# A change to a kernel

A Trainium2 kernel in raw Bass. Each change is traced through the code before it is run; then its result is given, and at the end why.

## The inputs

From the reference program:

~~~python
D_MODEL = 1024
BATCH = 1
SEQ = 1024
DEPTH = 2
GRID_W = 64
Q_BLOCK = 128
HEAD_DIM = 64
EPS = 1e-6
ROPE_THETA = 10000.0
A_HEADS = 8
A_KV_HEADS = 2
A_GROUPS = A_HEADS // A_KV_HEADS
A_Q = A_HEADS * HEAD_DIM
A_KV = A_KV_HEADS * HEAD_DIM
A_OUT = A_Q
B_HEADS = 8
B_NOPE = 64
B_ROPE = 32
B_V = 64
B_Q_LORA = 256
B_KV_LORA = 128
B_OUT = B_HEADS * B_V
C_HEADS = 16
C_KV_HEADS = 4
C_GROUPS = C_HEADS // C_KV_HEADS
C_Q = C_HEADS * HEAD_DIM
C_KV = C_KV_HEADS * HEAD_DIM
WINDOW = 128
EVEN_IN = A_Q + 2 * A_KV + A_OUT + B_Q_LORA + B_KV_LORA + B_ROPE + B_OUT
EVEN_MIX = A_OUT + B_OUT
ODD_IN = C_Q + 2 * C_KV + C_Q
ODD_MIX = C_Q
N_EVEN = (DEPTH + 1) // 2
N_ODD = DEPTH // 2
DEPTH_2 = 1
CHUNK = 64
D_MIX = D_MODEL
D_LRU = D_MIX // 2
LRU_BLOCKS = 8
LRU_BLOCK = D_LRU // LRU_BLOCKS
CONV_WIDTH = 4
LRU_C = 8.0
GLA_HEADS = 4
GLA_DV = (D_MIX - D_LRU) // GLA_HEADS
GLA_DK = GLA_DV // 2
GLA_K = GLA_HEADS * GLA_DK
GLA_V = GLA_HEADS * GLA_DV
GATE_RANK = 16
GATE_TAU = 16.0
def setup_inputs(seed=0):
    out = dict(first_inputs(seed))
    for name, value in second_inputs(seed + 1).items():
        if name != "x":
            out[name + "_2"] = value
    return out
def setup_inputs(seed=0):
    import zlib
    import numpy as np
    out = dict(_drawn_inputs(seed))
    spreads = {}
    factors = {'norm_w': 8.0,
     'a_q_norm': 8.0,
     'a_k_norm': 8.0,
     'b_q_lora_norm': 8.0,
     'b_kv_lora_norm': 8.0,
     'c_sink': 8.0,
     'norm1_2': 2.899,
     'lru_ba_2': 36.326,
     'lru_bi_2': 32.542,
     'gla_b_alpha_2': 8.0,
     'gla_norm_2': 6.818,
     'norm2_2': 4.29,
     'final_norm_2': 7.767,
     'conv_b_2': 3.217}
    for name, (base, spread) in spreads.items():
        noise = np.random.default_rng([zlib.crc32(name.encode()), seed]).standard_normal(out[name].shape)
        drawn = base * np.exp(spread * noise) if base else spread * noise
        out[name] = __import__('jax').numpy.asarray(drawn.astype(out[name].dtype))
    for name, factor in factors.items():
        out[name] = (out[name] * factor).astype(out[name].dtype)
    return out
~~~

## The kernel

This version passes the check below. Parts that the changes do not touch are left out, as marked.

~~~python
from contextlib import ExitStack
import numpy as np
import concourse.bass as bass
from concourse import mybir
F32 = mybir.dt.float32
F32R = mybir.dt.float32r
ALU = mybir.AluOpType
ACT = mybir.ActivationFunctionType
AX_X = mybir.AxisListType.X
P = 128
SEQ = 1024
DM = 1024
TT = SEQ // P
DT = DM // P
HALF = 512
# ... lines 16 to 47 left out
    at = angles(tok, B_ROPE)
# ... lines 49 to 56 left out
    at, where = 0, {}
# ... lines 58 to 61 left out
class Signal:
    def __init__(self, sem, known):
        self.sem, self.known, self.n, self.values = sem, known, 0, {}
    def up(self, *key, by=1):
        self.n += by
        self.values[key] = self.n
        return self.sem, by
    def landed(self, *key):
        return self.up(*key, by=16)
    def at(self, *key):
        return self.sem, (1 if self.known is None else self.known[key])
# ... lines 73 to 79 left out
    def up(self, *key):
        return self.chain.up(self.name, *key)
    def at(self, *key):
        return self.chain.at(self.name, *key)
def rows(i, n=P):
    return slice(i * n, (i + 1) * n)
def halves(h):
    return slice(h * HALF, (h + 1) * HALF)
def build(nc, d, where, known):
    pe, act, dve, pool, sp = nc.tensor, nc.scalar, nc.vector, nc.gpsimd, nc.sync
# ... lines 90 to 95 left out
    def place(name, kb, shape, dt=F32):
        return nc.alloc_sbuf_tensor_at(name, shape, dt, offset=BASE + int(kb * 1024))
# ... lines 98 to 100 left out
    ps = ctx.enter_context(nc.psum_tensor("ps", [P, 8, HALF], F32))
    def pair(b, r=slice(0, P)):
        return ps[r, b:b + 2, :].rearrange("p b n -> p (b n)")
    MOD = place("MOD", 0, [P, 48])
# ... lines 105 to 123 left out
    X = place("X", 3, [P, DT, SEQ])
    SQX = place("SQX", 35, [P, 3, SEQ])
    MIX = place("MIX", 79.5, [P, DT, SEQ])
# ... lines 127 to 130 left out
    HH = place("HH", 143.5, [P, DT, SEQ], F32R)
    HL = place("HL", 175.5, [P, DT, SEQ], F32R)
# ... lines 133 to 135 left out
    FIRST = Stage(X, SQX, HH, HL)
# ... lines 137 to 142 left out
    def tile(*args, **more):
        tiles.append(Tile(*args, **more))
        return len(tiles) - 1
    def cols(w, c0, m=P):
        v = w.rearrange("(k p) n -> p k n", p=P)
        return lambda dst: [(dst, v[:, :, c0:c0 + m])]
# ... lines 149 to 156 left out
    w_high, w_low, w_used = signal("w_high"), signal("w_low"), signal("w_used")
    ev_act, ev_dve = signal("ev_act"), signal("ev_dve")
    def evicted(t):
        return (ev_act if tiles[t].gone == "act" else ev_dve).at(t)
    def sp_weights(t):
        if t >= 2:
            sp.wait_ge(*w_low.at(t - 2))
        raw, _, _ = places(t)
        for dst, src in tiles[t].pieces(raw):
            sp.dma_start(dst, src).then_inc(*w_loaded[t % 2].landed(t))
    def act_high(t):
        raw, high, _ = places(t)
        user = t - 2
        while user >= 0 and tiles[user].own:
            user -= 2
        act.wait_ge(*w_loaded[t % 2].at(t))
        if user >= 0:
            act.wait_ge(*w_used.at(user))
        act.activation(high[:, :, :], raw[:, :, :], ACT.Copy).then_inc(*w_high.up(t))
    def pool_low(t):
        raw, high, low = places(t)
        pool.wait_ge(*w_high.at(t))
        pool.tensor_tensor(low[:, :, :], raw[:, :, :], high[:, :, :].bitcast(F32), ALU.subtract).then_inc(*w_low.up(t))
    def pe_feature(t, k, high, low):
        s, w = t % 2, tiles[t]
        _, wh, wl = places(t)
        if k == 0:
            pe.wait_ge(*w_low.at(t))
# ... lines 185 to 187 left out
        terms = ((both, high), (both, low)) if w.stacked else ((wh, high), (wh, low), (wl, high))
        for n, (wt, x) in enumerate(terms):
            for h in range(2):
                last = pe.matmul(ps[0:w.out, 2 * s + h, :], wt[:, k, :], x[:, k, halves(h)],
                                 start=(k == 0 and n == 0), stop=(k == w.kt - 1 and n == len(terms) - 1))
        if k == w.kt - 1:
            last.then_inc(*w_used.up(t))
        return last
    def pe_tile(t, high, low, made=None, beside=None):
        for k in range(tiles[t].kt):
            if made:
                pe.wait_ge(*made(k))
            pe_feature(t, k, high, low)
            if beside:
                beside(k)
    def pe_tile_freeing(t, high, low, freed):
        for k in range(tiles[t].kt):
            last = pe_feature(t, k, high, low)
            if k < tiles[t].kt - 1:
                last.then_inc(*freed.up(k))
    def pe_two_tiles(first, second, high, low, made):
        for k in range(DT - 2):
            pe.wait_ge(*made(k))
            pe_feature(first, k, high, low)
            pe_feature(second, k, high, low)
        for t in (first, second):
            for k in range(DT - 2, DT):
                pe.wait_ge(*made(k))
                pe_feature(t, k, high, low)
    def act_evict(t, dst, func=ACT.Copy, scale=1.0):
        act.wait_ge(*w_used.at(t))
        act.activation(dst, pair(2 * (t % 2), slice(0, tiles[t].out)), func, scale=scale).then_inc(*ev_act.up(t))
    even_in, odd_in, second_in = d["even_w_in"][0], d["odd_w_in"][0], d["w_in_2"][0]
    EVEN_LAT = [tile(cols(even_in, E_CQ + i * P)) for i in range(3)]
    EVEN_V = tile(cols(even_in, E_V))
    EVEN_KR = tile(cols(even_in, E_KR, B_ROPE), m=B_ROPE, gone="dve", stacked=True)
    QK_ORDER = (4, 0, 1, 2, 3)
    EVEN_QK = [tile(cols(even_in, E_Q + i * P)) for i in QK_ORDER]
    EVEN_GATES = [tile(cols(even_in, c0 + i * P)) for i in range(4) for c0 in (E_GA, E_GB)]
    EVEN_PROJ = EVEN_LAT + [EVEN_V, EVEN_KR] + EVEN_QK + EVEN_GATES
    uq = d["b_w_uq"][0].rearrange("(k p) (h e) -> p k h e", p=P, e=B_NOPE + B_ROPE)
    def nope(i):
        def pieces(dst):
            v = dst.rearrange("p k (h e) -> p k h e", h=2)
            return [(v[:, k, :, :], uq[:, k, 2 * i:2 * i + 2, 0:B_NOPE]) for k in range(2)]
        return pieces
    def ropes(i):
        def pieces(dst):
            v = dst.rearrange("p k (h e) -> p k h e", h=4)
            return [(v[:, k, :, :], uq[:, k, 4 * i:4 * i + 4, B_NOPE:]) for k in range(2)]
        return pieces
    B_PARTS = [("n", 0), ("k", 0), ("r", 0), ("r", 1), ("n", 1), ("k", 1), ("n", 2), ("k", 2), ("n", 3), ("k", 3)]
    uk = d["b_w_uk"][0].rearrange("c h e -> c (h e)")
# ... lines 241 to 247 stand in the diff
    S_LRU = [tile(cols(second_in, S_LX + i * P), gone="dve", own=None if i else LRU_FIRST) for i in range(4)]
    S_Z16 = tile(cols(second_in, S_Z, 16), m=16, gone="dve", stacked=True)
    S_KEY = [tile(cols(second_in, S_K + i * P), gone="dve") for i in range(2)]
    S_VAL = [tile(cols(second_in, S_V + i * P), gone="dve") for i in range(4)]
    S_QRY = [tile(cols(second_in, S_Q + i * P), gone="dve") for i in range(2)]
    S_GATES = [tile(cols(second_in, c0 + i * P), gone="dve") for c0 in (S_LG, S_G) for i in range(4)]
    S_OUT = [tile(cols(d["w_out_2"][0], i * P), gone="dve") for i in range(8)]
    def act_two_tiles(first):
        act_high(first)
        act_high(first + 1)
    sq_made, sq_summed = signal("sq_made"), signal("sq_summed")
    tok_summed, ms_made, sr_made, rc_made = signal("tok_summed"), signal("ms_made"), signal("sr_made"), signal("rc_made")
    spread_made, spread_turned = signal("spread_made"), signal("spread_turned")
    def act_square(n, f, buffer=None, gain=1.0, made=sq_made, summed=sq_summed, at=FIRST):
        buffer = buffer or at.sq
        if f >= 2:
            act.wait_ge(*summed.at(n, f - 2))
        act.activation(buffer[:, f % 2, :], at.x[:, f, :], ACT.Square, scale=gain).then_inc(*made.up(n, f))
    def act_last_square(n, h, buffer=None, gain=1.0, made=sq_made, summed=sq_summed, at=FIRST):
        buffer, f = buffer or at.sq, DT - 1
        act.wait_ge(*summed.at(n, f - 2))
        act.activation(buffer[:, f % 2, halves(h)], at.x[:, f, halves(h)], ACT.Square, scale=gain).then_inc(*made.up(n, f, h))
    def dve_add_last_square(n, h, buffer=SQX, made=sq_made, summed=sq_summed):
        f = DT - 1
        dve.wait_ge(*made.at(n, f, h))
        dve.wait_ge(*summed.at(n, f - 1))
        dve.tensor_tensor(buffer[:, 2, halves(h)], buffer[:, 2, halves(h)], buffer[:, f % 2, halves(h)], ALU.add).then_inc(
            *summed.up(n, f, h))
    def dve_no_squares(n, buffer=SQX, summed=sq_summed):
        dve.memset(buffer[:, 2, :], 0.0).then_inc(*summed.up(n, -1))
    def dve_add_square(n, f, buffer=SQX, made=sq_made, summed=sq_summed):
        dve.wait_ge(*made.at(n, f))
        dve.wait_ge(*summed.at(n, f - 1))
        dve.tensor_tensor(buffer[:, 2, :], buffer[:, 2, :], buffer[:, f % 2, :], ALU.add).then_inc(*summed.up(n, f))
    def pe_stay_awake(n, bank):
        for _ in range(n):
            pe.matmul(ps[:, bank, 0:P], IDENT[:, :], IDENT[:, :], start=True, stop=True)
    def pe_token_sums(n, bank, buffer=SQX, summed=sq_summed, by_halves=True):
        if not by_halves:
            pe.wait_ge(*summed.at(n, DT - 1))
        for t in range(TT):
            if by_halves and t % 4 == 0:
                pe.wait_ge(*summed.at(n, DT - 1, t // 4))
            last = pe.matmul(ps[:, bank, t:t + 1], buffer[:, 2, rows(t)], ONEC[:, 0:1], start=True, stop=True)
# ... lines 292 to 299 left out
    def dve_spread(n, rc, at=FIRST, spot=None):
        spot = at.sq[:, 0, :] if spot is None else spot
        dve.wait_ge(*rc_made.at(n))
        for h in range(2):
            dve.tensor_copy(spot[:, halves(h)].rearrange("p (t n) -> p t n", t=4),
                            rc[:, 4 * h:4 * h + 4].unsqueeze(2).to_broadcast([P, 4, P])).then_inc(*spread_made.up(n, h))
    def pe_spread(n, at=FIRST, spot=None, bank=6):
# ... lines 307 to 313 left out
    def dve_normalize(n, gain, shift, turned=None, at=FIRST, plain=None):
        dve.wait_ge(*spread_turned.at(turned or n))
        for f in range(DT + 1):
# ... lines 317 to 323 left out
            if f:
                p = f - 1
                dve.wait_ge(*n_high.at(n, p))
                dve.scalar_tensor_tensor(at.low[:, p, :], T1[:, p % 2, :], shift[:, p:p + 1] if shift is not None else 0.0,
                                         at.high[:, p, :].bitcast(F32), ALU.add, ALU.subtract).then_inc(*n_low.up(n, p))
# ... lines 329 to 337 left out
    m_high, m_low = signal("m_high"), signal("m_low")
    def act_split_mix(n, mix):
        for f in range(DT):
            act.activation(HH[:, f, :], mix(f), ACT.Copy).then_inc(*m_high.up(n, f))
    def dve_split_mix(n, mix):
        for f in range(DT):
            dve.wait_ge(*m_high.at(n, f))
            dve.tensor_tensor(HL[:, f, :], mix(f), HH[:, f, :].bitcast(F32), ALU.subtract).then_inc(*m_low.up(n, f))
    def dve_last_residual(t, gate=None, at=FIRST):
        f = DT - 1
        dve.wait_ge(*w_used.at(t))
        for h in range(2):
            dve.scalar_tensor_tensor(at.x[:, f, halves(h)], ps[:, 2 * (t % 2) + h, :], gate[:, f:f + 1] if gate is not None else 1.0,
                                     at.x[:, f, halves(h)], ALU.mult, ALU.add).then_inc(*(ev_dve.up(t) if h else ev_dve.up(t, 0)))
    def dve_residual(t, f, gate=None, at=FIRST):
        dve.wait_ge(*w_used.at(t))
        dve.scalar_tensor_tensor(at.x[:, f, :], pair(2 * (t % 2)), gate[:, f:f + 1] if gate is not None else 1.0, at.x[:, f, :],
                                 ALU.mult, ALU.add).then_inc(*ev_dve.up(t))
    def act_out_tiles(ts, n, more=None, at=FIRST):
        for f, t in enumerate(ts):
            if f + 1 < DT:
                act_high(t + 1)
            if f == DT - 1:
                break
            act.wait_ge(*ev_dve.at(t))
            act_square(n, f, at=at)
            if more:
                more(f)
        for h in range(2):
            act.wait_ge(*(ev_dve.at(t) if h else ev_dve.at(t, 0)))
            act_last_square(n, h, at=at)
            if more:
                more(DT - 1, h)
# ... lines 371 to 383 left out
    for pack, columns, of in ((PACKA, COLA, rows_a), (PACKB, COLB, rows_b)):
        r0 = 0
        for name, src, n in of:
# ... lines 387 to 405 left out
    def sp_mod_rows(n):
# ... lines 407 to 409 left out
        sp.dma_start(MKW[:, n % 2, :], d["ada_w"][layer, rows(k), part * DM:(part + 1) * DM]).then_inc(*mk_loaded[n % 2].landed(n))
# ... lines 411 to 428 left out
    def dve_mod_part(m):
# ... lines 430 to 432 left out
        dve.tensor_tensor(MOD[:, c], ps[:, 6, 0:DT], col["ada_b"][:, c], ALU.add).then_inc(*mod_made.up("part", m))
# ... lines 434 to 441 left out
    def sp_start():
        sp.dma_start(IDENT[:, :], const("ident")).then_inc(*ident_in.landed())
# ... lines 444 to 447 left out
        for i, (dst, src) in enumerate(packs):
            sp.dma_start(dst, src).then_inc(*packs_in.landed(i))
        for k in range(DT):
            if k >= 4:
                sp.wait_ge(*awk_used.at(k - 4))
            sp.dma_start(AWK[:, k % 4, :], d["ada_w"][0, rows(k), 0:2 * DM]).then_inc(*awk_loaded[k % 4].landed(k))
# ... lines 454 to 477 left out
    def act_start():
# ... lines 479 to 487 left out
        for f in range(DT):
            act.wait_ge(*x_turned.at(f))
            act.activation(X[:, f, :], pair(2 * (f % 2)), ACT.Copy).then_inc(*x_copied.up(f))
# ... lines 491 to 503 left out
    def dve_scaled(f):
        dve.wait_ge(*x_copied.at(f))
        dve.tensor_tensor(XN[:, f, :], X[:, f, :], pair(6), ALU.mult).then_inc(*xn_made.up(f))
    def dve_start():
# ... lines 508 to 531 left out
        dve.tensor_tensor(MOD[:, 0:16], ps[:, 4, 0:16], col["ada_b"][:, 0:16], ALU.add).then_inc(*mod_made.up(0, "sum", "first"))
        dve.wait_ge(*mod_made.at(0, "sum", "first"))
        dve_mod_gain(0)
    def dve_modulate():
        for f in range(DT + 1):
# ... lines 537 to 542 left out
            if f:
                p = f - 1
                dve.wait_ge(*n_high.at(0, p))
                dve.tensor_tensor(HL[:, p, :], T1[:, p % 2, :], HH[:, p, :].bitcast(F32), ALU.subtract).then_inc(
# ... lines 547 to 571 left out
    CQH, CQL = place("CQH", 35, [P, 2, SEQ], F32R), place("CQL", 15, [P, 2, SEQ], F32R)
    CKH, CKL = place("CKH", 23, [P, 1, SEQ], F32R), place("CKL", 27, [P, 1, SEQ], F32R)
# ... lines 574 to 590 left out
    def sp_swap(r, src, dst, parts, width=16):
# ... lines 592 to 651 left out
    def dve_rope_add(r, dst, cos, sin, rows_=slice(0, P)):
# ... lines 653 to 866 left out
    QN, KN, QR = place("QN", 143.5, [P, 4, SEQ]), place("KN", 159.5, [P, 4, SEQ]), place("QR", 175.5, [P, 2, SEQ])
# ... lines 868 to 888 left out
    def act_query(D, h, piece):
# ... lines 890 to 896 left out
        else:
            src, at = QR[rows(h % 4, 32), h // 4, :], rope_parts_of(h)[piece - 3]
# ... lines 899 to 904 left out
    def rest_query(eng, D, h, piece):
# ... lines 906 to 911 left out
        elif piece == 2:
            eng.wait_ge(*k_high.at(g, h))
            eng.tensor_tensor(D.KS[h % 2][HD - base:2 * HD - base, :], KN[base:base + HD, h // 2, :],
                              D.KS[h % 2][base:base + HD, :].bitcast(F32), ALU.subtract).then_inc(*k_low.up(g, h))
        else:
            src, parts = QR[rows(h % 4, 32), h // 4, :], rope_parts_of(h)
            at = parts[piece - 1]
            eng.wait_ge(*r_high.at(g, h, 1))
            eng.tensor_tensor(D.QRS[h % 2][at:at + 32, :], src, D.QRS[h % 2][parts[0]:parts[0] + 32, :].bitcast(F32),
                              ALU.subtract).then_inc(*r_low.up(g, h, piece - 3))
    def pool_values(D, h):
# ... lines 923 to 929 left out
        pool.tensor_tensor(v[:, :, HD:P], D.values(h), v[:, :, 0:HD].bitcast(F32), ALU.subtract).then_inc(*v_low.up(g, h))
# ... lines 931 to 978 left out
    def dve_dense(D):
        g = D.tag
        for s in range(N + 6):
# ... lines 982 to 985 left out
            if 2 <= s < N + 2:
# ... lines 987 to 989 left out
                for j in range(2):
                    dve.wait_ge(*h_out.at(g, p, j))
                    at = (slice(0, P), slice(4 * j, 4 * j + 4), rows(p % 2))
                    dve.tensor_tensor(D.PTL[p // 2 % 2][at], ps[:, 4 + j, :].rearrange("p (k n) -> p k n", k=4),
                                      D.PTH[p // 2 % 2][at].bitcast(F32), ALU.subtract).then_inc(*l_out.up(g, p, j))
# ... lines 995 to 1099 left out
    def dve_a_key(g):
        dve.wait_ge(*k_high.at("A", g))
        dve.tensor_tensor(A.KS[g][rows(1 - g, HD), :], QKA[rows(g, HD), 4, :], A.KS[g][rows(g, HD), :].bitcast(F32),
                          ALU.subtract).then_inc(*first_lows[1].up("A", g))
# ... lines 1104 to 1116 left out
    def pool_attention_a():
        pool.wait_ge(*va_copied.at())
        pool.wait_ge(*w_used.at(EVEN_PROJ[-1]))
        def beside(s):
            if s in (18, 20):
# ... lines 1122 to 1124 left out
                pool.wait_ge(*w_low.at(t))
            elif s == 22:
                pool.wait_ge(*uv_high.at())
                pool_in_turn()
                pool.tensor_tensor(UVL[:, :], UV[:, :], UVH[:, :].bitcast(F32), ALU.subtract).then_inc(*uv_low.up())
# ... lines 1130 to 1134 left out
    def sp_b_proj():
        for t in B_PROJ[:2]:
            sp_weights(t)
        sp.wait_ge(*w_used.at(EVEN_PROJ[-1]))
        sp.dma_start(UV[:, :], d["b_w_uv"][0].rearrange("c h e -> c (h e)")).then_inc(*uv_in.landed())
# ... lines 1140 to 1153 left out
    def pe_b_proj():
        pe.wait_ge(*e_done.at("A", N - 1))
        pe.wait_ge(*uv_low.at())
        for i, t in enumerate(B_PROJ):
            high, low = (CKH, CKL) if B_PARTS[i][0] == "k" else (CQH, CQL)
# ... lines 1159 to 1162 left out
    def act_b_proj():
        for i, t in enumerate(B_PROJ):
            part, n = B_PARTS[i]
            if 1 <= i < len(B_PROJ) - 1:
                act_high(t + 1)
# ... lines 1168 to 1189 left out
    def pool_b_proj():
        pool_in_turn()
        for t in B_PROJ[2:]:
            pool_low(t)
    def dve_b_proj():
        for r in range(2):
            g, dst = BG[:, (r + 1) % 2, :], QR[:, r, :]
            dve.wait_ge(*swap_landed(B_ROT + r, P))
            dve.tensor_tensor(BT2[:, r, :], BT2[:, r, :], SINB[:, :], ALU.mult).then_inc(*rope_parts.up(f"B{r}", 0))
            dve.tensor_tensor(g, g, COSB[:, :], ALU.mult).then_inc(*rope_parts.up(f"B{r}", 1))
            dve.wait_ge(*rope_parts.at(f"B{r}", 1))
            dve.tensor_tensor(dst, BT2[:, r, :], g, ALU.add).then_inc(*rope_added.up(f"B{r}"))
            if r == 0:
                rest_query(dve, B, 0, 0)
                rest_query(dve, B, 0, 1)
        for piece in (3, 4, 2):
            rest_query(dve, B, 0, piece)
    def act_attention_b():
        def beside(s):
            if s == 16:
                act_high(EVEN_OUT[0])
        act_dense(B, beside)
    def dve_attention_b():
        dve_dense(B)
    def pe_attention_b():
        pe.wait_ge(*vb_copied.at(TT - 1))
        pe_dense(B, [evicted(t) for t in B_PROJ[-2:]])
    def pool_attention_b():
        pool.wait_ge(*vb_copied.at(TT - 1))
        pool.wait_ge(*w_used.at(B_PROJ[-1]))
        def beside(s):
            if s == 18:
                pool_in_turn()
# ... lines 1223 to 1266 stand in the diff
    QC, KC = place("QC", 3, [P, DT, SEQ]), place("KC", 35, [P, 2, SEQ])
    VC, VFC = place("VC", 43, [P, TT, C_KV * HD]), place("VFC", 51, [P, 2, SEQ])
    vc_turned, vc_copied = signal("vc_turned"), signal("vc_copied")
    soft = signal("soft")
    GATE67 = place("GATE67", 103.5, [P, 26, SEQ])
    def mix_of(f):
# ... lines 1273 to 1280 stand in the diff
              SEVEN: ((0, 1), (1, 1), ALU.subtract), SIX: ((1, 0), (0, 0), ALU.subtract)}
    O_PLAIN = {THREE: (0, 0), FOUR: (1, 1)}
    O_SHARES = {ONE: ((0, 0, 1), (1, 1, 1)), TWO: ((1, 0, 1), (1, 1, -1)), THREE: ((0, 1, 1), (1, 1, 1)),
                FOUR: ((0, 0, 1), (1, 0, 1)), FIVE: ((0, 1, 1), (0, 0, -1)), SIX: ((1, 1, 1),), SEVEN: ((0, 0, 1),)}
    EARLY, LATE = ODD_KV[2] % 2, ODD_KV[3] % 2
    O_RAW = place("O_RAW", 79.5, [P, DT, SEQ])
    O_HIGH = place("O_HIGH", 79.5, [P, DT, SEQ], F32R)
    O_S3, O_S3R = place("O_S3", 59, [P, 2, DT // 2, HALF], F32R), place("O_S3R", 67, [P, DT // 2, HALF])
    O_W = [[place("O_W00", 111.5, [P, DT, P]), place("O_W01", 115.5, [P, DT, P])],
           [place("O_W10", 127.5 + 4 * LATE, [P, DT, P]), place("O_W11", 135.5 + 4 * LATE, [P, DT, P])]]
    O_SLOT = (119.5, 123.5, 127.5 + 4 * EARLY, 135.5 + 4 * EARLY)
    O_WH = [place(f"O_WH{i}", kb, [P, DT // 2, P], F32R) for i, kb in enumerate(O_SLOT)]
    O_WL = [place(f"O_WL{i}", kb + 2, [P, DT // 2, P], F32R) for i, kb in enumerate(O_SLOT)]
    O_WS = [place(f"O_WS{i}", kb + 2, [P, DT // 2, P]) for i, kb in enumerate(O_SLOT)]
    GST = place("GST", 51, [P, 2, SEQ])
    O_RSUM = {THREE: O_S3R[:, :, :], SIX: O_RAW[:, K1, T_2], FOUR: O_RAW[:, K2, T_1], ONE: O_RAW[:, K2, T_2], SEVEN: O_RAW[:, K1, T_1]}
    O_X = {THREE: (O_S3[:, 0], O_S3[:, 1]), FIVE: (HH[:, K2, T_2], HL[:, K2, T_2]), TWO: (HH[:, K1, T_1], HL[:, K1, T_1]),
           SIX: (HH[:, K1, T_2], HL[:, K1, T_2]), FOUR: (HH[:, K2, T_1], HL[:, K2, T_1]),
           SEVEN: (O_HIGH[:, K1, T_2], O_HIGH[:, K1, T_1]), ONE: (O_HIGH[:, K2, T_1], O_HIGH[:, K2, T_2])}
    ow_in, od_used = [signal("od_w_in0"), signal("od_w_in1")], signal("od_used")
    od_wsum, od_wlow = signal("od_pool").steps("wsum", "wlow")
    od_raw, od_high, od_whigh, od_copied, gate_made = signal("od_act").steps("raw", "high", "whigh", "copied", "gate")
    od_sum, od_low, od_added = signal("od_dve").steps("sum", "low", "added")
    gates_out = [signal("gates_out0"), signal("gates_out1")]
    gates_in = [signal(f"gates_in{i}") for i in range(C_KV)]
    def od_step(j, o):
        return O_STEPS.index((j, o))
    def od_end(j):
        return len(O_ORDER[j]) * (j + 1) - 1
    def od_sharers(j, g, n):
        return [o for o in O_ORDER[j] if any(share[:2] == (g, n) for share in O_SHARES[o])]
    def od_moved(j, o, g, n):
        return (od_copied if od_sharers(j, g, n)[0] == o else od_added).at(j, o, g, n)
    def od_whole(j, g, n):
        return od_moved(j, od_sharers(j, g, n)[-1], g, n)
    def od_out(j, g, n):
        return GST[:, g, halves(n)] if j < C_KV else QC[:, 2 * (j - C_KV) + g, halves(n)]
    def od_block(j, g, c):
        return O_W[j % 2][g][:, (K1, K2)[c], :]
    def sp_odd_pair(j):
        if j >= 2:
            sp.wait_ge(*od_wlow.at(od_end(j - 2)))
        elif j == 1:
            sp.wait_ge(*w_used.at(ODD_KV[3]))
        else:
            sp.wait_ge(*n_low.at(1, DT - 1))
            sp.wait_ge(*od_raw.at(DT - 1))
        c0 = O_G + 2 * P * j if j < C_KV else O_Q + 2 * P * (j - C_KV)
        for g in range(2):
            for dst, src in cols(odd_in, c0 + g * P)(O_W[j % 2][g][:, :, :]):
                sp.dma_start(dst, src).then_inc(*ow_in[j % 2].landed(j, g))
    def sp_gates_out(j):
        for g in range(2):
            sp.wait_ge(*gate_made.at(j, g))
            sp.dma_start(d["gates"][:, 2 * j + g, :], GST[:, g, :]).then_inc(*gates_out[g].landed(j))
    def sp_gates_in():
        for f in range(8):
            if f == 0:
                sp.wait_ge(*od_used.at(od_step(NB - 1, SEVEN)))
                for g in range(2):
                    sp.wait_ge(*gates_out[g].at(C_KV - 1))
            elif f == 4:
                sp.wait_ge(*od_used.at(od_step(NB - 1, ONE)))
            elif f == 7:
                sp.wait_ge(*od_used.at(od_end(NB - 1)))
            sp.dma_start(mix_of(f), d["gates"][:, f, :]).then_inc(*gates_in[f // 2].landed(f))
# ... lines 1347 to 1353 stand in the diff
        sp.dma_start(SLOPE[:, :], const("slopes")).then_inc(*c_tables.landed(1))
        sp.dma_start(SINK[:, :], d["c_sink"][0:1, :].to_broadcast([P, C_HEADS])).then_inc(*c_tables.landed(2))
        for j in range(NB):
            sp_odd_pair(j)
            if 2 <= j < 2 + C_KV:
                sp_gates_out(j - 2)
        sp_gates_in()
    def pe_odd_free(q):
        j, o = O_STEPS[q]
        for g, n, _ in O_SHARES[o]:
            pe.wait_ge(*od_moved(j, o, g, n))
    def pe_odd_product(q):
        j, o = O_STEPS[q]
        bank = q % 8
        pe.wait_ge(*od_wlow.at(q))
        if q >= 8:
            pe_odd_free(q - 8)
        elif bank < 4:
            pe.wait_ge(*evicted(ODD_KV[2 + (bank // 2 != EARLY)]))
        else:
            pe.wait_ge(*vc_copied.at(bank // 2 - 2))
        high, low = O_X[o]
        for k in range(DT // 2):
            if j == 0 and o in O_RSUM and k % 2 == 0:
                pe.wait_ge(*od_low.at(o, k // 2))
            for m, (w, x) in enumerate(((O_WH, high), (O_WH, low), (O_WL, high))):
                last = pe.matmul(ps[:, bank, :], w[q % ORING][:, k, :], x[:, k, :], start=(k == 0 and m == 0),
                                 stop=(k == DT // 2 - 1 and m == 2))
        last.then_inc(*od_used.up(q))
    def pe_odd_proj():
        pe_two_tiles(ODD_KV[0], ODD_KV[1], HH, HL, lambda k: n_low.at(1, k))
        pe_tile(ODD_KV[2], HH, HL)
        pe_tile(ODD_KV[3], HH, HL)
        for q in range(len(O_STEPS)):
            pe_odd_product(q)
            if q < 2:
                pe.wait_ge(*ev_act.at(ODD_KV[2 + q]))
# ... lines 1391 to 1393 left out
    def act_odd_high(o):
        for i in range(2):
            act.wait_ge(*od_sum.at(o, i))
            if o == THREE:
                act.wait_ge(*w_used.at(ODD_KV[0]))
            elif o in (SIX, FOUR):
                act.wait_ge(*w_used.at(ODD_KV[3]))
            else:
                act.wait_ge(*od_low.at(SIX if o == SEVEN else FOUR, i))
            c = slice(2 * i, 2 * i + 2)
            act.activation(O_X[o][0][:, c, :], O_RSUM[o][:, c, :], ACT.Copy).then_inc(*od_high.up(o, i))
    def act_odd_weight(q):
        j, o = O_STEPS[q]
        if o in O_SUMS:
            act.wait_ge(*od_wsum.at(q))
            src = O_WS[q % ORING][:, :, :]
        else:
            act.wait_ge(*ow_in[j % 2].at(j, 1))
            if q >= ORING:
                act.wait_ge(*od_used.at(q - ORING))
            else:
                act.wait_ge(*w_used.at(ODD_KV[2]))
                act.wait_ge(*w_low.at(ODD_KV[3]))
            src = od_block(j, *O_PLAIN[o])
        act.activation(O_WH[q % ORING][:, :, :], src, ACT.Copy).then_inc(*od_whigh.up(q))
    def act_odd_copies(q):
        j, o = O_STEPS[q]
        act.wait_ge(*od_used.at(q))
        for g, n, sign in O_SHARES[o]:
            if od_sharers(j, g, n)[0] == o:
# ... lines 1424 to 1429 left out
                act.activation(od_out(j, g, n), ps[:, q % 8, :], ACT.Copy, scale=float(sign)).then_inc(*od_copied.up(j, o, g, n))
# ... lines 1431 to 1435 left out
    def act_odd_proj():
        act_two_tiles(ODD_KV[0])
        def plain(f):
            act.activation(O_RAW[:, f, :], T1[:, f % 2, :], ACT.Identity, bias=MOD[:, 24 + f:25 + f]).then_inc(*od_raw.up(f))
# ... lines 1440 to 1471 left out
    def pool_odd_sum(q):
# ... lines 1473 to 1476 left out
        pool.wait_ge(*ow_in[j % 2].at(j, 1))
        if q >= ORING:
            pool.wait_ge(*od_used.at(q - ORING))
        else:
            pool.wait_ge(*w_used.at(ODD_KV[2]))
            pool.wait_ge(*w_low.at(ODD_KV[3]))
        pool.tensor_tensor(O_WS[q % ORING][:, :, :], od_block(j, *a), od_block(j, *b), op).then_inc(*od_wsum.up(q))
    def pool_odd_low(q):
        j, o = O_STEPS[q]
        pool.wait_ge(*od_whigh.at(q))
        src = O_WS[q % ORING][:, :, :] if o in O_SUMS else od_block(j, *O_PLAIN[o])
        pool.tensor_tensor(O_WL[q % ORING][:, :, :], src, O_WH[q % ORING][:, :, :].bitcast(F32),
                           ALU.subtract).then_inc(*od_wlow.up(q))
    def pool_odd_proj():
# ... lines 1491 to 1497 left out
        pool.wait_ge(*od_wlow.at(od_end(NB - 1)))
# ... lines 1499 to 1502 left out
    def dve_odd_sum(o):
        for i in range(2):
            c, e = slice(2 * i, 2 * i + 2), slice(DT // 2 + 2 * i, DT // 2 + 2 * i + 2)
            r11, r12, r21, r22 = O_RAW[:, c, T_1], O_RAW[:, c, T_2], O_RAW[:, e, T_1], O_RAW[:, e, T_2]
            if o == THREE:
                dve.wait_ge(*od_raw.at(DT // 2 + 2 * i + 1))
                dve.wait_ge(*w_used.at(ODD_KV[0]))
                a, b, op = r12, r22, ALU.subtract
            elif o == SIX:
                dve.wait_ge(*od_sum.at(THREE, i))
# ... lines 1513 to 1515 left out
            elif o == ONE:
                dve.wait_ge(*od_sum.at(THREE, i))
                a, b, op = r11, r22, ALU.add
            else:
                for before in (SIX, FOUR, ONE):
                    dve.wait_ge(*od_sum.at(before, i))
                a, b, op = r21, r22, ALU.add
            dve.tensor_tensor(O_RSUM[o][:, c, :], a, b, op).then_inc(*od_sum.up(o, i))
    def dve_odd_low(o):
        for i in range(2):
            c = slice(2 * i, 2 * i + 2)
            dve.wait_ge(*od_high.at(o, i))
            dve.tensor_tensor(O_X[o][1][:, c, :], O_RSUM[o][:, c, :], O_X[o][0][:, c, :].bitcast(F32),
                              ALU.subtract).then_inc(*od_low.up(o, i))
    def dve_odd_adds(q):
        j, o = O_STEPS[q]
        for g, n, sign in O_SHARES[o]:
            sharers = od_sharers(j, g, n)
            i = sharers.index(o)
            if i:
                dve.wait_ge(*od_used.at(q))
                for share in O_SHARES[o]:
                    if od_sharers(j, *share[:2])[0] == o:
                        dve.wait_ge(*od_copied.at(j, o, *share[:2]))
                dve.wait_ge(*od_moved(j, sharers[i - 1], g, n))
                dve.tensor_tensor(od_out(j, g, n), od_out(j, g, n), ps[:, q % 8, :],
                                  ALU.add if sign > 0 else ALU.subtract).then_inc(*od_added.up(j, o, g, n))
# ... lines 1543 to 1592 left out
    def dve_first_query(t):
        dve.wait_ge(*c_query_high.at(t))
        dve.tensor_tensor(C_QL[:, t, :], QC[:, t, :], C_QH[t][:, :].bitcast(F32), ALU.subtract).then_inc(*c_query_low0.up(t))
    def dve_first_keys(r):
        dve.wait_ge(*c_key_high.at(0, r))
        dve.tensor_tensor(C_KL[0][rows(r, HD), :], KC[0:HD, 0, :], C_KH[0:HD, 0, :].bitcast(F32),
                          ALU.subtract).then_inc(*c_key_low0.up(0, r))
    NG = C_KV * TT
    NU = 2 * NG
    C_KH, C_QL = place("C_KH", 59, [P, C_KV, SEQ], F32R), place("C_QL", 3, [P, DT, SEQ], F32R)
    C_KL = [place(f"C_KL{i}", kb, [P, SEQ], F32R) for i, kb in enumerate((107.5, 149.75, 153.75, 157.75))]
    C_QH = [place(f"C_QH{i}", kb, [P, SEQ], F32R) for i, kb in enumerate((51, 55, 161.75, 165.75))]
    C_VS = place("C_VS", 169.75, [P, 2, TT, P], F32R)
    C_PTH, C_PTL = place("C_PTH", 177.75, [P, 2, 3, 4, P], F32R), place("C_PTL", 189.75, [P, 2, 3, 4, P], F32R)
# ... lines 1607 to 1629 left out
    def pe_c_scores(u):
        g, p = u // 2, u % 2
        i, n = g // TT, g % TT
        lo, hi, _ = window(n)
# ... lines 1634 to 1638 left out
        high, low = C_QH[t % 4], C_QL[:, t, :]
# ... lines 1640 to 1647 left out
    def pe_c_turn(u):
        p = u % 2
        lo, hi, _ = window(u // 2 % TT)
# ... lines 1651 to 1665 left out
    def pe_c_values(g):
        i, n = g // TT, g % TT
        lo, hi, _ = window(n)
# ... lines 1669 to 1679 left out
        last = len(O_STEPS)
# ... lines 1681 to 1712 left out
    def of_pair(u, pt):
        lo, hi, _ = window(u // 2 % TT)
# ... lines 1715 to 1717 left out
    def dve_c_low(u):
        low, turned = of_pair(u, C_PTL)
        high, _ = of_pair(u, C_PTH)
# ... lines 1721 to 1737 left out
    def dve_c_add(g):
# ... lines 1739 to 1741 left out
        for e in range(2):
            high, low = (x.rearrange("p (t e n) -> p e t n", t=2, e=2)[:, e]
# ... lines 1744 to 1780 left out
    def act_c_raise(u, j):
        g, hd = u // 2, 2 * (u % 2) + j
        lo, hi, _ = window(g % TT)
# ... lines 1784 to 1789 left out
    def act_c_high(u):
        high, turned = of_pair(u, C_PTH)
# ... lines 1792 to 1977 left out
    VT, SS, VG = place("VT", 3, [P, TT, GLA_V]), place("SS", 19, [P, 2, NCH, P]), place("VG", 19, [P, 4, SEQ])
    ZT, INS, LA0 = place("ZT", 35, [P, SEQ]), place("INS", 39, [P, SEQ]), place("LA0", 43, [P, SEQ])
    BD, LX, QG = place("BD", 47, [P, 4, 2, P]), place("LX", 51, [P, 2, SEQ + 3]), place("QG", 51, [P, 2, SEQ])
    CV, RG, INV, AG, E2 = (place(n, 59.25 + 4 * i, [P, SEQ]) for i, n in enumerate(("CV", "RG", "INV", "AG", "E2")))
    IG = place("IG", 103.5, [P, SEQ])
    GATE = place("GATE", 71.25, [P, 2, SEQ])
# ... lines 1984 to 1989 left out
    Q_SCALE = (GLA_K // GLA_HEADS) ** -0.5
# ... lines 1991 to 2230 left out
    def dve_evict_scaled(j):
        t = S_PROJ[j]
        dst, scale = (GATE[:, j % 2, :], 1.0) if j >= 13 else (QG[:, j - 11, :], Q_SCALE) if j >= 11 else (VG[:, j - 7, :], 1.0) \
# ... lines 2234 to 2295 left out
    def dve_state(c):
        for f in range(2):
            bank = 4 + 2 * (c % 2) + f
# ... lines 2299 to 2397 left out
        act_out_tiles(S_OUT, 3, more, at=LAST)
# ... lines 2399 to 2414 left out
        dve_last_residual(t, at=LAST)
# ... lines 2416 to 2420 left out
    NPAIR, NPROD, RING, HK, NPLAIN = D_FF // P, 7, 6, DT // 2, 2
# ... lines 2422 to 2425 left out
    WSR = place("WSR", 95, [P, RING, HK, P])
# ... lines 2427 to 2488 left out
    def act_weight_high(j, o):
        q = at_use(j, o)
        if is_sum(j, o):
            act.wait_ge(*ws_sum.at(q))
            src = WSR[:, q % RING, :, :]
        else:
# ... lines 2495 to 2497 left out
            src = w_block(*plain_block(j, o))
        act.activation(WSH[:, q % RING, :, :], src, ACT.Copy).then_inc(*ws_high.up(q))
    def pool_weight_low(j, o):
        q = at_use(j, o)
        src = WSR[:, q % RING, :, :] if is_sum(j, o) else w_block(*plain_block(j, o))
# ... lines 2503 to 2637 left out
        for i, dst in enumerate({M3: (CG[:, N2], CU[:, N2]), M5: (CG[:, N1],), M2: (CU[:, N1],)}[o]):
# ... lines 2639 to 2731 left out
    def dve_add(j, name, after, dst, a, b, op=ALU.add, copied=None, waits=()):
# ... lines 2733 to 2738 left out
    def dve_after(j, o):
        bank = [ps[:, b, :] for b in range(4)]
# ... lines 2741 to 2945 left out
def kernel(**inputs):
# ... lines 2947 to 2958 left out
    _, known = program(None)
    nc, _ = program(known)
    r = run_bass_kernel_spmd(nc, [{f"in_{name}": a for name, a in arrays.items()}], core_ids=[0])
    return r.results[0]["out_x"]
~~~

## The check

Each version is built for the chip and then run in the instruction-level simulator with its race detector on. The run must end, and the outputs must be finite and agree with the reference within bounds. A version can fail by a data race, a semaphore race, a deadlock, NaN or inf, wrong values, a read of memory that it has not written, or a refusal by the build. The simulator fills memory that was never written with NaN and refuses most reads of bytes that still belong to an earlier tile. The race detector takes semaphore waits and drains, with what follows from them, as order. Queue order serves between TensorE's matmuls and transposes, except in the row-tile case below; on another engine it does not order a compute instruction's write after an earlier compute instruction's read, whatever the distance. It also counts as data races, when nothing orders them, two engines on one PSUM bank and 32-partition quadrant, reads included; two matmuls from different row tiles of one tiling mode into one bank and quadrant; and two Pool instructions in which different Q7 cores both read or both write the same 16 partitions, the cores being counted from each operand's start partition. A wait on an engine's compute instruction covers its earlier compute instructions. Most reads of SBUF or PSUM bytes last written under another tensor's name are refused, padding included.

## Change 1, to the kernel above

~~~diff
--- before.py
+++ after.py
@@ -241,7 +241,7 @@
     B_PROJ = [tile(cols(uk, i * P), kt=1) if part == "k" else tile((nope if part == "n" else ropes)(i), kt=2)
               for part, i in B_PARTS]
     EVEN_FIRST, ODD_FIRST = own_places("EVEN_FIRST", 111.5, 115.5, 63), own_places("ODD_FIRST", 35, 39, 47)
-    EVEN_OUT = [tile(cols(d["even_w_out"][0], i * P), gone="dve", own=None if i else EVEN_FIRST) for i in range(8)]
+    EVEN_OUT = [tile(cols(d["even_w_out"][0], i * P), gone="dve", own=None if i else EVEN_FIRST) for i in range(2)]
     KEYS_FIRST, LRU_FIRST = own_places("KEYS_FIRST", 59, 63, 67), own_places("LRU_FIRST", 67.25, 71.25, 75.25)
     ODD_KV = [tile(cols(odd_in, O_K + i * P), own=None if i else KEYS_FIRST) for i in range(4)]
     ODD_OUT = [tile(cols(d["odd_w_out"][0], i * P), gone="dve", own=None if i else ODD_FIRST) for i in range(8)]
@@ -1223,44 +1223,232 @@
                 pool_low(EVEN_OUT[0])
                 pool.wait_ge(*w_low.at(EVEN_OUT[0]))
         pool_dense(B, beside)
+    ONE, TWO, THREE, FOUR, FIVE, SIX, SEVEN = range(1, 8)
+    ORING, K1, K2, T_1, T_2 = 4, slice(0, DT // 2), slice(DT // 2, DT), halves(0), halves(1)
+    E_PAIRS = ((2, 3), (4, 5), (7, 6))
+    E_ORDER = [(THREE, FIVE, TWO, SIX, FOUR, SEVEN, ONE)] * 2 + [(THREE, FIVE, TWO, SIX, FOUR, ONE, SEVEN)]
+    E_STEPS = [(j, o) for j in range(len(E_PAIRS)) for o in E_ORDER[j]]
+    NE = len(E_STEPS)
+    SLOT_0, SLOT_1 = (EVEN_OUT[1] + 1) % 2, EVEN_OUT[1] % 2
+    E_W = [[place("E_W00", 119.5 + 4 * SLOT_0, [P, DT, P]), place("E_W01", 111.5, [P, DT, P])],
+           [place("E_W10", 127.5 + 4 * SLOT_1, [P, DT, P]), place("E_W11", 135.5 + 4 * SLOT_1, [P, DT, P])]]
+    E_SLOT = (127.5 + 4 * SLOT_0, 135.5 + 4 * SLOT_0, 115.5, 119.5 + 4 * SLOT_1)
+    E_WH = [place(f"E_WH{i}", kb, [P, DT // 2, P], F32R) for i, kb in enumerate(E_SLOT)]
+    E_WL = [place(f"E_WL{i}", kb + 2, [P, DT // 2, P], F32R) for i, kb in enumerate(E_SLOT)]
+    E_WS = [place(f"E_WS{i}", kb + 2, [P, DT // 2, P]) for i, kb in enumerate(E_SLOT)]
+    E_S3, E_S3R = place("E_S3", 47, [P, 2, DT // 2, HALF], F32R), place("E_S3R", 55, [P, DT // 2, HALF])
+    NGATE = place("NGATE", 1.875, [P, DT])
+    def e_bank(q):
+        return (q + 4) % 8
+    def e_end(j):
+        return 7 * (j + 1) - 1
+    def e_block(j, g, c):
+        return E_W[j % 2][g][:, (K1, K2)[c], :]
+    def e_operand(o):
+        return (E_S3[:, 0], E_S3[:, 1]) if o == THREE else O_X[o]
+    def e_raw_sum(o):
+        return {THREE: E_S3R[:, :, :], SIX: MIX[:, K1, T_2], FOUR: MIX[:, K2, T_1], ONE: MIX[:, K2, T_2], SEVEN: MIX[:, K1, T_1]}[o]
+    def e_shares(q):
+        j, o = E_STEPS[q]
+        return [(j, o, g, n) for g, n, _ in O_SHARES[o]]
+    def e_last(j, g, n):
+        return [o for o in E_ORDER[j] if any(share[:2] == (g, n) for share in O_SHARES[o])][-1]
+    def sp_even_pair(j):
+        if j == 2:
+            sp.wait_ge(*od_wlow.at("e", e_end(0)))
+        elif j == 1:
+            sp.wait_ge(*w_used.at(EVEN_OUT[1]))
+        else:
+            sp.wait_ge(*w_low.at(EVEN_OUT[0]))
+        for g, f in enumerate(E_PAIRS[j]):
+            for dst, src in cols(d["even_w_out"][0], f * P)(E_W[j % 2][g][:, :, :]):
+                sp.dma_start(dst, src).then_inc(*ow_in[j % 2].landed("e", j, g))
     def sp_even_out():
         sp.wait_ge(*rope_added.at("B1"))
         sp_weights(EVEN_OUT[0])
         sp.wait_ge(*mixed.at("B", N // 2 - 1))
         sp_weights(EVEN_OUT[1])
+        sp_even_pair(0)
         sp.dma_start(X[:, :, :], d["spill"]).then_inc(*x_back.landed(0))
-        for t in EVEN_OUT[2:]:
-            sp_weights(t)
+        sp_even_pair(1)
+        sp_even_pair(2)
+    def pe_even_product(q):
+        j, o = E_STEPS[q]
+        bank = e_bank(q)
+        pe.wait_ge(*od_wlow.at("e", q))
+        if q >= 8:
+            for share in e_shares(q - 8):
+                pe.wait_ge(*od_added.at("e", *share))
+        elif bank < 4:
+            pe.wait_ge(*ev_dve.at(EVEN_OUT[0] if bank // 2 == EVEN_OUT[0] % 2 else EVEN_OUT[1]))
+        high, low = e_operand(o)
+        for k in range(DT // 2):
+            if j == 0 and o in O_RSUM and k % 2 == 0:
+                pe.wait_ge(*od_low.at("e", o, k // 2))
+            for m, (w, x) in enumerate(((E_WH, high), (E_WH, low), (E_WL, high))):
+                last = pe.matmul(ps[:, bank, :], w[q % ORING][:, k, :], x[:, k, :], start=(k == 0 and m == 0),
+                                 stop=(k == DT // 2 - 1 and m == 2))
+        last.then_inc(*od_used.up("e", q))
     def pe_even_out():
         pe.wait_ge(*e_done.at("B", N - 1))
         pe_stay_awake(14, 2 * (EVEN_OUT[0] % 2))
-        for f, t in enumerate(EVEN_OUT):
-            pe_tile(t, HH, HL, made=(lambda k: m_low.at(0, k)) if f == 0 else None)
-        pe_stay_awake(8, 4)
+        pe_tile(EVEN_OUT[0], HH, HL, made=lambda k: m_low.at(0, k))
+        pe_tile(EVEN_OUT[1], HH, HL)
+        for q in range(NE):
+            pe_even_product(q)
+        for share in e_shares(NE - 8):
+            pe.wait_ge(*od_added.at("e", *share))
+        pe_stay_awake(8, e_bank(NE))
         pe_token_sums(1, 4)
         pe_stay_awake(5, 5)
         pe_spread(1)
         pe_stay_awake(13, 0)
+    def act_even_sum_high(o):
+        for i in range(2):
+            act.wait_ge(*od_sum.at("e", o, i))
+            if o in (SIX, FOUR):
+                act.wait_ge(*w_used.at(EVEN_OUT[1]))
+            elif o != THREE:
+                act.wait_ge(*od_low.at("e", SIX if o == SEVEN else FOUR, i))
+            c = slice(2 * i, 2 * i + 2)
+            act.activation(e_operand(o)[0][:, c, :], e_raw_sum(o)[:, c, :], ACT.Copy).then_inc(*od_high.up("e", o, i))
+    def act_even_weight(q):
+        j, o = E_STEPS[q]
+        if o in O_SUMS:
+            act.wait_ge(*od_wsum.at("e", q))
+            src = E_WS[q % ORING][:, :, :]
+        else:
+            act.wait_ge(*ow_in[j % 2].at("e", j, 1))
+            if q >= ORING:
+                act.wait_ge(*od_used.at("e", q - ORING))
+            src = e_block(j, *O_PLAIN[o])
+        act.activation(E_WH[q % ORING][:, :, :], src, ACT.Copy).then_inc(*od_whigh.up("e", q))
+    def act_even_squares(q):
+        j, o = E_STEPS[q]
+        if j < 2 and o == E_ORDER[j][-1]:
+            for g, f in enumerate(E_PAIRS[j]):
+                for n in range(2):
+                    act.wait_ge(*od_added.at("e", j, e_last(j, g, n), g, n))
+                act_square(1, f)
+        elif j == 2 and o == ONE:
+            for n in range(2):
+                act.wait_ge(*od_added.at("e", j, e_last(j, 1, n), 1, n))
+            act_square(1, DT - 2)
+        elif j == 2 and o == SEVEN:
+            for n in (1, 0):
+                act.wait_ge(*od_added.at("e", j, e_last(j, 0, n), 0, n))
+                act_last_square(1, n)
     def act_even_out():
         act.wait_ge(*mixed.at("B", N // 2 - 1))
         act_split_mix(0, lambda f: MIX[:, f, :])
-        act_out_tiles(EVEN_OUT, 1)
+        act_high(EVEN_OUT[1])
+        act_even_weight(0)
+        act_even_weight(1)
+        act_even_sum_high(THREE)
+        act_even_weight(2)
+        act_even_sum_high(SIX)
+        act_even_sum_high(FOUR)
+        for f, t in enumerate(EVEN_OUT):
+            act.wait_ge(*ev_dve.at(t))
+            act_square(1, f)
+        act_even_sum_high(SEVEN)
+        act_even_sum_high(ONE)
+        for q in range(NE):
+            if q + ORING - 1 < NE:
+                act_even_weight(q + ORING - 1)
+            act_even_squares(q)
         act_root(1)
+    def pool_even_sum(q):
+        j, o = E_STEPS[q]
+        if o not in O_SUMS:
+            return
+        a, b, op = O_SUMS[o]
+        pool.wait_ge(*ow_in[j % 2].at("e", j, 1))
+        if q >= ORING:
+            pool.wait_ge(*od_used.at("e", q - ORING))
+        elif q == 2:
+            pool.wait_ge(*w_used.at(EVEN_OUT[0]))
+        elif q == 3:
+            pool.wait_ge(*w_low.at(EVEN_OUT[1]))
+        pool.tensor_tensor(E_WS[q % ORING][:, :, :], e_block(j, *a), e_block(j, *b), op).then_inc(*od_wsum.up("e", q))
+    def pool_even_low(q):
+        j, o = E_STEPS[q]
+        pool.wait_ge(*od_whigh.at("e", q))
+        src = E_WS[q % ORING][:, :, :] if o in O_SUMS else e_block(j, *O_PLAIN[o])
+        pool.tensor_tensor(E_WL[q % ORING][:, :, :], src, E_WH[q % ORING][:, :, :].bitcast(F32),
+                           ALU.subtract).then_inc(*od_wlow.up("e", q))
     def pool_even_out():
         pool_in_turn()
-        for t in EVEN_OUT[1:]:
-            pool_low(t)
+        pool_low(EVEN_OUT[1])
+        pool_even_sum(0)
+        for q in range(NE):
+            if q + 1 < NE:
+                pool_even_sum(q + 1)
+            pool_even_low(q)
+    def dve_even_sum(o):
+        for i in range(2):
+            c, e = slice(2 * i, 2 * i + 2), slice(DT // 2 + 2 * i, DT // 2 + 2 * i + 2)
+            r11, r12, r21, r22 = MIX[:, c, T_1], MIX[:, c, T_2], MIX[:, e, T_1], MIX[:, e, T_2]
+            if o in (SIX, ONE):
+                dve.wait_ge(*od_sum.at("e", THREE, i))
+            elif o == SEVEN:
+                for before in (SIX, FOUR, ONE):
+                    dve.wait_ge(*od_sum.at("e", before, i))
+            a, b, op = {THREE: (r12, r22, ALU.subtract), SIX: (r11, r12, ALU.add), FOUR: (r21, r11, ALU.subtract),
+                        ONE: (r11, r22, ALU.add), SEVEN: (r21, r22, ALU.add)}[o]
+            dve.tensor_tensor(e_raw_sum(o)[:, c, :], a, b, op).then_inc(*od_sum.up("e", o, i))
+    def dve_even_low(o):
+        for i in range(2):
+            c = slice(2 * i, 2 * i + 2)
+            dve.wait_ge(*od_high.at("e", o, i))
+            dve.tensor_tensor(e_operand(o)[1][:, c, :], e_raw_sum(o)[:, c, :], e_operand(o)[0][:, c, :].bitcast(F32),
+                              ALU.subtract).then_inc(*od_low.up("e", o, i))
+    def dve_even_adds(q):
+        j, o = E_STEPS[q]
+        dve.wait_ge(*od_used.at("e", q))
+        for g, n, sign in O_SHARES[o]:
+            f = E_PAIRS[j][g]
+            sharers = [p for p in E_ORDER[j] if any(share[:2] == (g, n) for share in O_SHARES[p])]
+            i = sharers.index(o)
+            if i:
+                dve.wait_ge(*od_added.at("e", j, sharers[i - 1], g, n))
+            gate = MOD[:, 16 + f:17 + f] if sign > 0 else NGATE[:, f:f + 1]
+            dve.scalar_tensor_tensor(X[:, f, halves(n)], ps[:, e_bank(q), :], gate, X[:, f, halves(n)], ALU.mult,
+                                     ALU.add).then_inc(*od_added.up("e", j, o, g, n))
+    def dve_even_squares(q):
+        j, o = E_STEPS[q]
+        if j and o == E_ORDER[j][2]:
+            for f in E_PAIRS[j - 1]:
+                dve_add_square(1, f)
+        elif j == 2 and o == SEVEN:
+            dve_add_square(1, DT - 2)
+            for n in (1, 0):
+                dve_add_last_square(1, n)
     def dve_even_out():
         dve.wait_ge(*mixed.at("B", N // 2 - 1))
+        dve.tensor_scalar(NGATE[:, :], MOD[:, 16:24], -1.0, None, ALU.mult).then_inc(*od_sum.up("gate"))
         dve_split_mix(0, lambda f: MIX[:, f, :])
+        dve_even_sum(THREE)
+        dve_even_low(THREE)
+        dve_even_sum(SIX)
+        dve_even_sum(FOUR)
+        dve_even_low(SIX)
+        dve_even_low(FOUR)
         dve_no_squares(1)
         dve.wait_ge(*x_back.at(0))
-        for f, t in enumerate(EVEN_OUT[:-1]):
+        for f, t in enumerate(EVEN_OUT):
             dve_residual(t, f, MOD[:, 16:24])
-            dve_add_square(1, f)
-        dve_last_residual(EVEN_OUT[-1], MOD[:, 16:24])
-        for h in range(2):
-            dve_add_last_square(1, h)
+        dve_even_sum(ONE)
+        dve_even_sum(SEVEN)
+        dve_even_low(SEVEN)
+        dve_even_low(ONE)
+        dve.wait_ge(*od_sum.at("gate"))
+        for q in range(NE):
+            dve_even_adds(q)
+            if q == 1:
+                for f in range(2):
+                    dve_add_square(1, f)
+            dve_even_squares(q)
         dve.wait_ge(*tok_summed.at(1))
         dve_inverse_root(1, ps[:, 4, 0:TT], RC)
         dve_spread(1, RC)
@@ -1273,8 +1461,7 @@
         return GATE67[:, 25 * (f - 6), :] if f >= 6 else MIX[:, f, :]
     def mix_pair(i, n):
         return GATE67[:, 0:26:25, rows(n)] if i == C_KV - 1 else MIX[:, 2 * i:2 * i + 2, rows(n)]
-    NB, ORING, K1, K2, T_1, T_2 = 8, 4, slice(0, DT // 2), slice(DT // 2, DT), halves(0), halves(1)
-    ONE, TWO, THREE, FOUR, FIVE, SIX, SEVEN = range(1, 8)
+    NB = 8
     O_ORDER = [(THREE, FIVE, TWO, SIX, FOUR, SEVEN, ONE)] * (NB - 1) + [(SEVEN, ONE, THREE, FIVE, TWO, SIX, FOUR)]
     O_STEPS = [(j, o) for j in range(NB) for o in O_ORDER[j]]
     O_SUMS = {FIVE: ((0, 0), (0, 1), ALU.add), TWO: ((1, 0), (1, 1), ALU.add), ONE: ((0, 0), (1, 1), ALU.add),
@@ -1347,7 +1534,7 @@
     def sp_odd_proj():
         for t in ODD_KV[:3]:
             sp_weights(t)
-        sp.wait_ge(*ev_dve.at(EVEN_OUT[-1]))
+        sp.wait_ge(*od_added.at("e", 2, SEVEN, 0, 0))
         sp.dma_start(d["spill"], X[:, :, :]).then_inc(*x_spilled.landed(1))
         sp_weights(ODD_KV[3])
         sp.dma_start(AWAY[:, :], const("away")).then_inc(*c_tables.landed(0))
~~~

### Trace

1. The diff in order.
 - `EVEN_OUT` shrinks from 8 tiles to 2, so every later tile number drops by six.
 - New block: `E_W`, `E_WH`/`E_WL`/`E_WS`, `E_S3` at 47, `E_S3R` at 55, `NGATE` at 1.875, and `sp_even_pair` on `ow_in`.
 - `pe_even_product` uses banks `(q + 4) % 8`. The ACT, Pool and DVE parts use `od_*` with an "e" key.
 - `ORING`, `K1` and the product names move earlier, and `NB = 8` stays.
 - `sp_odd_proj` waits on `od_added.at("e", 2, SEVEN, 0, 0)` before the spill. The loop `for t in ODD_KV[:3]: sp_weights(t)` above it is unchanged.

2. Names. `O_SUMS`, `O_SHARES`, `O_X`, `ow_in` and `od_*` are assigned later in `build`. The new functions read them only when called, and the new block's own top-level statements need only names set in it or before it. This closes if the calls follow all definitions; the calls themselves are left out.

3. Map in KiB. `MIX` is 79.5 to 111.5. `EVEN_FIRST` is 111.5, 115.5, 63. The waits in the new code fit the order raw, high, low: 111.5 is reused after `w_low`, 115.5 after `w_used`. The ordinary slots fit raw 119.5+4s, high 127.5+4s, low 135.5+4s. Ring slot 0 is 127.5+4*SLOT_0, slot 1 is 135.5+4*SLOT_0, slot 2 is 115.5, and slot 3 is 119.5+4*SLOT_1, the raw place of `EVEN_OUT[1]`. `E_WH` takes 4*128*4 = 2 KiB, and `E_WL` and `E_WS` share the next 2 KiB.

4. First uses of the ring. q=2 waits `w_used.at(EVEN_OUT[0])` and q=3 waits `w_low.at(EVEN_OUT[1])`, both on Pool. ACT inherits each through `od_wsum`, because TWO and SIX are in `O_SUMS`. `E_W10` and `E_W11` wait `w_used.at(EVEN_OUT[1])`. Entry to the ring closes.

5. `E_S3` holds 2*4*512*4 = 16 KiB, 47 to 63, and `E_S3R` holds 8 KiB, 55 to 63. The low half of THREE is therefore written over its raw sum by the same subtract, element on element. ACT has already read that sum, since `od_high` is waited for. The overlap with itself closes. PE reads `E_S3[:, 1]` at q=0, q=7 and q=14.

6. Can the engines lock? ACT makes weight 0 and weight 1, `sum_high(THREE)`, then weight 2. Pool runs sum 0, sum 1, low 0, sum 2, low 1, and sum 2 needs only `EVEN_OUT[0]` finished. At q=6 ACT has already issued weight 9, then squares features 2 and 3, which need `summed` 0 and 1. DVE adds those at its q=1. DVE's own wait for features 2 and 3 comes at q=9, after PE's operand for q=9 is ready. At q=13 ACT squares features 4 and 5, and DVE adds them at q=16. For j=2, g=0 is feature 7 and g=1 is feature 6, matching `DT - 2` and the last square. No cycle appears.

7. PSUM. q=0 to 3 use banks 4 to 7; q=4 to 7 use banks 0 to 3 after `ev_dve` of the owning tile. From q=8 each product waits for the additions of q-8, which are DVE's only reads of that bank. The last bank touched by `pe_stay_awake` is `e_bank(21)` = 1, whose user q=13 is waited for. This closes.

8. Who frees the places for the next stage's weights? Formerly `sp_weights(ODD_KV[0])` waited `w_low` of `EVEN_OUT[6]`, and `ODD_KV[1]` waited for that of `EVEN_OUT[7]`. Now `ODD_KV[0]` is `EVEN_OUT[1] + 1`, so `sp.wait_ge(*w_low.at(t - 2))` names `EVEN_OUT[0]`, and for `ODD_KV[1]` it names `EVEN_OUT[1]`. Both are done before ring steps get far. The last new SP wait ahead of them is in `sp_even_pair(2)`: `od_wlow.at("e", e_end(0))`, which is q=6.

9. `ODD_KV[1]` has parity SLOT_1, so its raw place is 119.5+4*SLOT_1, exactly ring slot 3. Users of slot 3 are q=3, 7, 11, 15 and 19. After q=6 is split, SP may issue the DMA of 4 KiB there. ACT still has to write `E_WH3` and Pool `E_WL3` for q=11, 15 and 19, and PE has to read them. No wait in `sp_weights(ODD_KV[1])` names `od_used` of 19. Even the last such wait, q=6, does not cover q=7.

10. `ODD_KV[0]` uses `KEYS_FIRST` with 59 as raw. The DMA fills 59 to 63, which is `E_S3[:, 1]` for k=2 and 3. PE reads those bytes at q=7 and q=14, again with nothing after q=6 to hold SP. Could the new wait on `od_added.at("e", 2, SEVEN, 0, 0)` cover this? It stands after the loop over `ODD_KV[:3]`, so it orders only the spill and what follows. `ODD_KV[2]` waits `w_low.at(ODD_KV[0])`, which comes after ACT has left the even stage, so it closes.

11. The Trainium skill's DMA page says the ordering an author has is the completion semaphore, with waits made on the issuing sequencer before dispatch. No printed wait holds these two DMAs. The top-level call order and any SP work between `sp_even_out` and `sp_odd_proj` are left out. The small tables beside `NGATE` are left out too.

12. Forecast: the new arithmetic and its own semaphores hold together, but the shortened tile list moves the prefetch waits to tiles that finish early. The weight DMAs for `ODD_KV[0]` and `ODD_KV[1]` are unordered with PE reads of `E_S3` and with ring slot 3. A read refused for another tensor's name is possible on some timings, but the missing order holds on every schedule, so a data race should be reported first.

Verdict before the run: it fails with a data race (chance of passing: 8 in 100).

### Result

The version failed with a data race.

~~~text
RaceCondition: Single-core race (core 0)
WRITE(WR_80) without proper synchronization with prior op READ(E_WH3_180) which is PE instruction #4212, but this WRITE is only synchronized with PE instructions through #4210. The current op is SDMA packets on HWDGE queue of SP (qSPDynamicHW) engines 0,1,2,3,4,5,6,7,8,9,10,11,12,13,14,15 (#172 on engine 0).
Prior Instruction I-5950 :  PE Matmult out=[dt.float32@ps_set+3584:[[4096, 128], [1, 512]]] in=[dt.float32r@HL_84_set+512:[[8192, 128], [1, 512]], dt.float32r@E_WH3_180_set:[[512, 128], [1, 128]]] start_tensor_calc=False stop_tensor_calc=False tile_size=(128, 128) tile_position=(0, 0) 
Current Instruction I-558 :  SP DMACopy wait:S[w_low]>=30 out=[dt.float32@WR_80_set+1024:[[2048, 128], [128, 8], [1, 128]]] in=[dt.float32@in_odd_w_in_set+1152:[[2560, 128], [327680, 8], [1, 128]]] queue=qSPDynamicHW mode=Copy oob_is_err=True cce_op=AluOpType.bypass single_packet=False ant_dge_precooked=True  update:S[w_loaded1]+=16
~~~

## Trying a fix

Steps 9 and 10. `WR_80+1024` is slot 1 and weight offset 1152 is `ODD_KV[1]`; PE #4212 reads `E_WH3` into bank 7, hence q=3. SP must await `od_used` of q=19, slot 3's last user; this also covers `E_S3` at q=14 for `ODD_KV[0]`.

~~~diff
--- before.py
+++ after.py
@@ -1533,4 +1533,5 @@
             sp.dma_start(mix_of(f), d["gates"][:, f, :]).then_inc(*gates_in[f // 2].landed(f))
     def sp_odd_proj():
+        sp.wait_ge(*od_used.at("e", NE - 2))
         for t in ODD_KV[:3]:
             sp_weights(t)
~~~

The wait names product 19, so PE's reads of ring slot 3 and of `E_S3` are finished, and the ACT and Pool writes of that slot precede them through `od_wlow`. `ODD_KV[2]` already waits for work behind the even stage, so no new cycle is expected: q=19 needs only loads issued in `sp_even_out`. The residual risk is a hidden overlap in left-out places, such as the bytes beside `NGATE`, or SP work between the stages. Chance of passing: 80 in 100.

The patched version passed the check.

The run confirms that the patched version passes; it was not run on a chip. The wait cures the fault, yet it orders more than needed: `ODD_KV[0]` needs only q=14, so its overlap with products 15 to 19 is given up. By the printed code, a wait on q=14 before it and one on q=19 before `ODD_KV[1]` would also do. "bank 7, hence q=3" names the right product, but the bank alone does not show it: q=11 and q=19 use bank 7 and slot 3 too; `HL` at element 512 singles out q=3.

## Why change 1 failed

A DMA may refill a place that another engine's instructions read only after a wait that covers the last reader; the check takes semaphore waits as order. Formerly the two prefetches waited for the low parts of `EVEN_OUT[6]` and `EVEN_OUT[7]`, and no even ring used the bytes. On a chip the harm is real: the DMA can replace weights still needed, and the skill's DMA page offers only semaphore waits as order.

The trace in hindsight. The forecast was right, by the true cause. Steps 8 and 9 decided it: the shifted `t - 2` wait and the shared place. Step 9's "does not cover q=7" holds, but understates: the wait for q=6 orders SP with PE only through q=2, because Pool's sum for q=6 waited on `od_used` of q=2. So q=3 already races.

Step 7 is false where it says "The last bank touched by `pe_stay_awake` is `e_bank(21)` = 1"; later calls use banks 5 and 0, the last being 0. Its wait for q=13 is right.

Step 10's second race, on `E_S3`, is likely real in the failing version but is not named by the message; the patched version orders it through `od_used` of q=19, and no run tested it alone. Step 6's freedom from deadlock is supported by the patched version's pass. Step 11 named left-out call order; the message settles that nothing there ordered the pair.

To carry over. When a change shortens a list of prefetched tiles or puts other buffers on bytes that a later prefetch fills, recompute which tile each `t - 2` wait now names, and check that SP's waits, directly or through other waits, cover the last use of the bytes the next stage's DMA will fill.
